# A change to a kernel

A Trainium2 kernel in raw Bass. Each change is traced through the code before it is run; then its result is given, and at the end why.

## The inputs

From the reference program:

~~~python
D_MODEL = 2048
BATCH = 1
SEQ = 256
DEPTH = 2
CTX_LEN = 256
GRID_W = 64
N_EVEN = (DEPTH + 1) // 2
N_ODD = DEPTH // 2
ADA_CHUNKS = 6
NORM_EPS = 1e-6
A_WIDTH = D_MODEL // 2
A_HEAD_DIM = 64
A_HEADS = A_WIDTH // (2 * A_HEAD_DIM)
ROPE_BASE = 10000.0
Q_BLOCK = 128
B_WIDTH = D_MODEL - A_WIDTH
B_HEAD_DIM = 64
B_HEADS = B_WIDTH // B_HEAD_DIM
DECAY_LORA = 64
ICLR_LORA = 64
GATE_LORA = 160
GN_EPS = 64e-5
B_COLS = 3 * B_WIDTH + 2 * DECAY_LORA + 2 * ICLR_LORA + GATE_LORA
IN_COLS = 3 * A_WIDTH + B_COLS
CONV_WIDTH = 31
CONV_CH = D_MODEL
D_FF = 4 * D_MODEL
kernel_name = 'hybrid_diffattn_rwkv7_conformer_dit'
~~~

The reference program's inputs, by name, type and shape:

~~~text
x: float32 [1, 256, 2048]
c: float32 [1, 2048]
ctx: float32 [1, 256, 2048]
c_ctx: float32 [2048]
ada_w: float32 [2, 2048, 12288]
ada_b: float32 [2, 12288]
norm1_g: float32 [2, 2048]
norm2_g: float32 [2, 2048]
mlp_w1: float32 [2, 2048, 8192]
mlp_w2: float32 [2, 8192, 2048]
mix_in_w: float32 [1, 2048, 6560]
mix_out_w: float32 [1, 2048, 2048]
q_norm_g: float32 [1, 64]
k_norm_g: float32 [1, 64]
lambda_q1: float32 [1, 64]
lambda_k1: float32 [1, 64]
lambda_q2: float32 [1, 64]
lambda_k2: float32 [1, 64]
subln_g: float32 [1, 128]
shift_mu: float32 [1, 3488]
decay_w0: float32 [1, 2, 1024]
decay_up: float32 [1, 2, 64, 1024]
iclr_a0: float32 [1, 2, 1024]
iclr_up: float32 [1, 2, 64, 1024]
gate_up: float32 [1, 160, 1024]
k_k: float32 [1, 1024]
k_a: float32 [1, 1024]
r_k: float32 [1, 16, 64]
gn_w: float32 [1, 1024]
gn_b: float32 [1, 1024]
conv_pw1_w: float32 [1, 2048, 4096]
conv_pw1_b: float32 [1, 4096]
conv_dw_w: float32 [1, 31, 2048]
conv_dw_b: float32 [1, 2048]
conv_ln_g: float32 [1, 2048]
conv_ln_b: float32 [1, 2048]
conv_pw2_w: float32 [1, 2048, 2048]
conv_pw2_b: float32 [1, 2048]
~~~

## The kernel

This version passes the check below. Parts that the changes do not touch are left out, as marked.

~~~python
from contextlib import ExitStack
import itertools
import numpy as np
import concourse.bass as bass
from concourse import mybir
ALU = mybir.AluOpType
ACT = mybir.ActivationFunctionType
F32 = mybir.dt.float32
F32R = mybir.dt.float32r
AX_X = mybir.AxisListType.X
P = 128
D = 2048
# ... lines 13 to 16 left out
NB = 512
# ... lines 18 to 20 left out
HEADS = 8
HD = 64
# ... lines 23 to 68 left out
        t = t.reshape(2, P, HD).transpose(1, 0, 2)
        t = np.repeat(t[:, :, None], 2, 2).reshape(P, 2 * 2 * HD)
        return np.concatenate([t, t], 1)
    c["cos"], c["sin"] = lay(cos), lay(sin)
    return {k: np.ascontiguousarray(v, np.float32) for k, v in c.items()}
class Steps:
    def __init__(self, eng, sem):
        self.eng, self.sem, self.base, self.n = eng, sem, 0, 0
    def inc(self, ins):
        ins.then_inc(self.sem, 1)
        self.n += 1
    def wait(self):
        self.eng.wait_ge(self.sem, self.base + self.n)
    def link(self, ins):
        self.inc(ins)
        self.wait()
    def enter(self, i, per):
        self.start, self.per = self.base + self.n, per
        self.base, self.n = i * per + self.start, 0
    def leave(self, trips):
        assert self.n == self.per, ("steps per iteration", self.n)
        self.base, self.n = self.start + trips * self.per, 0
def rows_of(v):
    return v.rearrange("(j p) -> j p", p=P)
P0 = dict(n1g0=0, n1g1=16, n2g0=32, n2g1=48, dwb=64, lng=80, lnb=96)
P0_ROWS = 112
P1 = dict(pw1b=0, mu=32, a0=60, kk=76, ka=84, rk=92, gnw=100, gnb=108)
P1_ROWS = 116
(C_MR, C_MK, C_MV, C_A0, C_A1, C_KK, C_KA, C_RK, C_GW, C_GB) = range(10)
C_HR, C_OR, C_OKA = 10, 13, 16
C_N = 17
# ... lines 100 to 110 stand in the diff
    def __init__(self, reg, off):
        self.reg, self.off = reg, off
    def n(self, per, c=0):
        return self.reg * per + (self.off * per + c)
    def ds(self, n, first=0):
        return bass.ds(self.reg * n + (self.off * n + first), n)
    def next(self):
        return Pass(self.reg, self.off + 1)
    def last(self):
        return Pass(self.reg, self.off - 1)
def rwkv_memory(nc):
    t = {}
    with ExitStack() as s:
        def sb(name, *shape, dt=F32):
            t[name] = s.enter_context(nc.sbuf_tensor("rw_" + name, list(shape), dt))
        sb("smask", P, 2, 4 * P)
        sb("lmask", P, LEVELS, 2, HB)
        sb("tri", P, 2, P + 1)
        sb("blk", P, P)
        sb("table", P, HEADS, C_N)
        sb("cur", P, C_N)
        sb("gn", P, 2)
        sb("bv", P, SEQ)
        sb("rkv", P, 3, 2, SEQ + 2)
        sb("wup", P, 2, P)
        sb("aup", P, P)
        sb("gup", P, 2, P)
        sb("al", P, TOK)
        sb("th", P, 2, TOK)
        sb("sg", P, 2, SEQ)
        sb("r", P, SEQ)
# ... lines 142 to 190 left out
def build_trunk(nc, a, out):
    with ExitStack() as top:
# ... lines 193 to 239 left out
            with ExitStack() as t:
                diag = sb(t, "diag", [P, DIAG_SLOTS, PE_F, P])
            xa = sb(s, "xa", [P, KT, 2, SEQ], F32R)
            xa_hi, xa_lo = xa[:, :, 0, :], xa[:, :, 1, :]
            rdiag = sb(s, "rdiag", [P, 2, P])
            with ExitStack() as t:
                hT_hi = sb(t, "hT_hi", [P, KT, SEQ], F32R)
                hT_lo = sb(t, "hT_lo", [P, KT, SEQ], F32R)
                late = sb(t, "late", [P, NB])
            lpiece = [line[:, 2, :], line[:, 3, :], late[:, :]]
            lacc, lrow = line[:, 0:2, :], rdiag[:, 0, :]
            with ExitStack() as t:
                gpad = sb(t, "gpad", [P, KT, SEQ + 2 * PADW])
                cu = sb(t, "cu", [P, KT, SEQ])
        rw, at = rwkv_memory(nc)
        stage = hbuf[:, 0, :].rearrange("p (b n) -> p b n", n=NB)
        turn = hbuf[:, 1, 0:2 * NB].rearrange("p (s n) -> p s n", n=NB)
        table = lambda n: hbuf[:, 1, 2 * NB + n * P:2 * NB + (n + 1) * P].rearrange("p (t d) -> p t d", d=HD)
        cos_k, sin_k, cos_q, sin_q = table(0), table(1), table(2), table(3)
        gain_k, gain_q = table(4)[:, 0, :], table(4)[:, 1, :]
        head_k = hbuf[:, 1, 0:4 * P].rearrange("p (t n) -> p t n", n=P)
        head_q = hbuf[:, 1, 4 * P:6 * P].rearrange("p (t n) -> p t n", n=P)
        lq = hbuf[:, 1, 2 * NB + 5 * P:2 * NB + 7 * P].rearrange("p (i d) -> p i d", d=HD)
        turn_ss, turn_std = hbuf[:, 1, 4 * NB - P:4 * NB - P + 16], hbuf[:, 1, 4 * NB - P + 16:4 * NB - P + 32]
        sub, lam = hbuf[:, 1, 4 * NB - P + 32:4 * NB - P + 33], hbuf[:, 1, 4 * NB - P + 40:4 * NB - P + 48]
        raw_in = [sem(f"raw_in{c}") for c in range(NCH)]
        hi_done, lo_done = sem("hi_done"), sem("lo_done")
        pe_chunk = sem("pe_chunk")
        pe_ada = sem("pe_ada")
        ada_part = sem("ada_part")
        ada_st = sem("ada_st")
# ... lines 271 to 277 stand in the diff
        COLS = P0_ROWS + P1_ROWS + 2 * 96
        cst_in, cv_in, rows_in, x_in = sem("cst_in"), sem("cv_in"), sem("rows_in"), sem("x_in")
        init_done, sig_done, s_ready = sem("init_done"), sem("sig_done"), sem("s_ready")
        pt_ps, pt_ok = sem("pt_ps"), sem("pt_ok")
        xt_ok = sem("xt_ok")
        ADA_ORDER = [0, 4, 1, 5, 2, 6, 3, 7]
        mt_ps, cols_ok = sem("mt_ps"), sem("cols_ok")
        norm_std, norm_xn, tr_ps, tr_ts, tr_hi, tr_lo = (sem(n) for n in ("norm_std", "norm_xn", "tr_ps", "tr_ts", "tr_hi", "tr_lo"))
        norm_sq, norm_sum = sem("norm_sq"), sem("norm_sum")
        mix_ev_a, mix_ev_d = sem("mix_ev_a"), sem("mix_ev_d")
        mix_st = [sem(f"mix_st{b}") for b in range(4)]
        dve_s, act_s = sem("dve_steps"), sem("act_steps")
        bar = sem("stage_end")
        gate_in = sem("gate_in")
        out_done = sem("out_done")
        pool_go = sem("pool_go")
        w = {"in": a["mix_in_w"][0], "out": a["mix_out_w"][0], "pw1": a["conv_pw1_w"][0], "pw2": a["conv_pw2_w"][0]}
        def ada_src(layer, col):
            return a["ada_w"][layer].rearrange("(p k) n -> p k n", k=KT)[:, :, bass.ds(col, NB)]
        def weight_src(mat, col, n=NB, row=0):
            return mat[bass.ds(row, D), bass.ds(col, n)].rearrange("(k p) n -> p k n", p=P)
        def send(sp, src, n, before, between=None):
            for c in range(NCH):
                if before is not None:
                    kind, i = before
                    if kind == "product":
                        sp.wait_ge(hi_done, i * 4 + (c + 1))
                        sp.wait_ge(lo_done, i * 4 + (c + 1))
                    else:
                        sp.wait_ge(pe_ada, i * 4 + (c + 1))
                sp.dma_start(raw[:, c, :, 0:n], src[:, c * CHUNK:(c + 1) * CHUNK, :]).then_inc(raw_in[c], 16)
                if between:
                    between(c)
        def send_ada(sp, layer, col, before):
            send(sp, ada_src(layer, col), NB, before)
# ... lines 313 to 328 left out
        def act_ada(act, layer, col, q, slot, stored, acc):
            act.wait_ge(pe_ada, q * 4 + 4)
            act.wait_ge(ada_st, stored)
            nc.scalar.activation(part[:, slot, :], ps[:, ADA_ACC[acc], :], ACT.Copy).then_inc(ada_part, 1)
            act.wait_ge(ada_part, q + 1)
            act.dma_start(mod_d[layer, :, bass.ds(col, NB)], part[0:P:32, slot, :]).then_inc(ada_st, 16)
# ... lines 335 to 444 left out
        def act_first_split(act, c):
            act.wait_ge(raw_in[c], ADA_A * 16 + 16)
# ... lines 447 to 503 left out
                n = n0 + i
                act.wait_ge(tr_ts, n + 1)
                nc.scalar.activation(hi(i), tmpa[:, n % 2, :].rearrange("p (a t) -> p a t", a=per), ACT.Copy).then_inc(tr_hi, 1)
        def act_stats(act, q, x, xn, tiles):
            for t in range(tiles):
                ins = nc.scalar.activation(xn[:, t, :], x[:, t, :], ACT.Square, accum_out=small[:, t:t + 1])
            ins.then_inc(norm_sq, 1)
            act.wait_ge(norm_sq, q + 1)
            nc.scalar.activation(small[:, 4:4 + tiles], small[:, 0:tiles], ACT.Sqrt, scale=1.0 / D,
                                 bias=epsc[:, 0:1]).then_inc(norm_std, 1)
        def dve_scale(dve, q, steps, x, xn, tiles):
            dve.wait_ge(norm_std, q + 1)
            steps.link(nc.vector.reciprocal(small[:, 8:8 + tiles], small[:, 4:4 + tiles]))
            for t in range(tiles):
                ins = nc.vector.tensor_scalar(xn[:, t, :], x[:, t, :], small[:, 8 + t:9 + t], None, ALU.mult)
            ins.then_inc(norm_xn, 1)
        def mod_columns(pe, n):
            for m in range(n):
                mm = pe.matmul(ps[:, 6, 32 * m:32 * m + 32], mrow[:, m, :], sel[:, :], start=True, stop=True)
            mm.then_inc(mt_ps, 1)
        def parts_of(layer, chunk):
            return 4 if (layer, chunk) in PARTED else 1
        def load_mod_rows(pool, m, layer, chunk):
            for o in range(2):
                for g in range(parts_of(layer, chunk + o)):
                    r0, col = 32 * g + 16 * o, (chunk + o) * D
                    pool.dma_start(mrow[r0:r0 + 16, m, :], rows_of(mod_d[layer, g, col:col + D])).then_inc(rows_in, 16)
        GATES = [(0, 2), (0, 5), (1, 2), (1, 5)]
        GATE_END = [sum(16 + 16 * parts_of(*x) for x in GATES[:n + 1]) for n in range(4)] + [0]
        def gate_bias(pool, l, c):
            pool.dma_start(gate[:, :], a["ada_b"][l:l + 1, c * D:(c + 1) * D].to_broadcast([P, D])).then_inc(gate_in, 16)
# ... lines 535 to 541 stand in the diff
            eng.wait_ge(bar, 4 * n)
        def mix_bank(m, lane):
            return lane + 4 * (m % 2)
        def mix_out(m):
            if m < 6:
                tts = [2, 3] if m < 2 else [0, 1, 2, 3]
                banks = [0, 2] if m < 2 else [0, 1, 2, 3]
                return [(b, qkv_d[t * P:(t + 1) * P, m * NB:(m + 1) * NB], P, 0) for b, t in zip(banks, tts)]
            res = []
            for j in range(4):
                r0 = (m - 6) * NB + j * P
                rows = min(P, B_COLS - r0)
                t0 = SEQ if m < 8 or r0 >= GL0 else 0
                res.append((j, rwkv_d[r0:r0 + rows, t0:TOK], rows, t0))
            return res
        def mix_groups(m):
            g = []
            for b, dst, rows, t0 in mix_out(m):
                if m < 6:
                    t = (2 + b // 2) if m < 2 else b
                    g.append((False, (0, NB), lambda k, t=t: mx_hi[:, k, t * P:(t + 1) * P],
                              lambda k, t=t: mx_lo[:, k, t * P:(t + 1) * P], ps[:, mix_bank(m, b), :], True))
                else:
                    g.append((True, (b * P, (b + 1) * P), lambda k, t0=t0: mx_hi[:, k, t0:TOK],
                              lambda k, t0=t0: mx_lo[:, k, t0:TOK], ps[:, mix_bank(m, b), 0:TOK - t0], True))
            return g
        def evacuated(m, bank):
# ... lines 569 to 582 stand in the diff
                M_STEPS.append(min(M_STEPS[-1] + STEP_RATE[m], ADA_M * KT))
        M_SUM = {}
        for b in range(ADA_M):
            t = next(j for j in range(len(M_STEPS)) if M_STEPS[j] >= (b + 1) * KT) + 1
            while t % NCH not in (1, 2) or t in M_SUM:
                t += 1
            M_SUM[t] = b
        M_INSIDE = M_SUM
        def load_piece(sp, n):
            b, k = divmod(n, KT)
            layer, col = mix_ada(b)
            if n >= M_BUF:
                sp.wait_ge(macc_ok, n - M_BUF + 1)
            sp.dma_start(piece[n % M_BUF], ada_src(layer, col)[:, k, :]).then_inc(piece_in[n % M_BUF], 16)
        def piece_step(dve, n):
            b, k = divmod(n, KT)
            acc, scale = macc[b % 3], s32[:, k, 0:1]
            dve.wait_ge(piece_in[n % M_BUF], 16 * (n // M_BUF + 1))
            if k == 0:
                if b >= 3:
                    dve.wait_ge(mrow_ps, b - 2)
                nc.vector.tensor_scalar(acc, piece[n % M_BUF], scale, None, ALU.mult).then_inc(macc_ok, 1)
            else:
                dve.wait_ge(macc_ok, n)
                nc.vector.scalar_tensor_tensor(out=acc, in0=piece[n % M_BUF], scalar=scale, in1=acc,
                                               op0=ALU.mult, op1=ALU.add).then_inc(macc_ok, 1)
        def sum_rows(pe, m, c, b):
            pe.wait_ge(macc_ok, (b + 1) * KT)
            if m >= 1:
                pe.wait_ge(mix_ev_a, evacuated(m - 1, c - 1))
            pe_partition_sums(pe, mix_bank(m + 1, c - 1), macc[b % 3]).then_inc(mrow_ps, 1)
        def keep_rows(act, m, c, b):
            layer, col = mix_ada(b)
            act.wait_ge(mrow_ps, b + 1)
            act.wait_ge(mrow_st, 16 * b)
            nc.scalar.activation(mline, ps[:, mix_bank(m + 1, c - 1), 0:P], ACT.Copy).then_inc(mrow_ok, 1)
            act.wait_ge(mrow_ok, b + 1)
            store_rows(act, layer, col, mline).then_inc(mrow_st, 16)
# ... lines 621 to 732 left out
            return x.rearrange("p d (o t) -> p d o t", o=1).to_broadcast([P, x.shape[1], n, x.shape[2]])
        def scores_of(c):
            return rw["scl"][:, c - 2, :, :] if LAT[c] else rw["scc"][:, c, :, :]
        def bt(c, inst):
            return scores_of(c)[:, inst, 2 * P:3 * P] if LAT[c] else scores_of(c)[:, inst, P:2 * P]
        flat = lambda n: rw[n][:, :, :, :].rearrange("p d c s -> p (d c s)")
        lora_in = flat("ep").rearrange("p (j s t) -> p j s t", j=2, s=2)
        gate_rows = flat("en")[:, 0:2 * (SEQ + 2)].rearrange("p (s t) -> p s t", s=2)
        def rwkv_pool(pool, first):
            R = rw["rkv"]
            def load_inputs(x):
                pool.wait_ge(rws["v"], x.n(1, 1))
                pool.wait_ge(rws["z_ps"], x.n(2, 2))
                pool.wait_ge(rws["a_ps"], x.n(2, 2))
                pool.sem_inc(pool_go, 1)
                for j, r0 in ((1, AW), (2, 2 * AW)):
                    pool.dma_start(R[:, j, :, 1:SEQ + 1], rwkv_d[x.ds(P, r0), :].rearrange("p (s t) -> p s t", s=2)).then_inc(rws["in"], 16)
                pool.dma_start(R[:, 0, 1, 1:SEQ + 1], rwkv_d[x.ds(P), SEQ:TOK]).then_inc(rws["in"], 16)
                pool.dma_start(rw["wup"][0:HD, :, :], a["decay_up"][0].rearrange("d r n -> r d n")[:, :, x.ds(P)]).then_inc(rws["in"], 16)
                pool.dma_start(rw["aup"][:, :], a["iclr_up"][0].rearrange("d r n -> (d r) n")[:, x.ds(P)]).then_inc(rws["in"], 16)
                pool.dma_start(rw["wup"][HD:HD + 1, :, :], a["decay_w0"][:, :, x.ds(P)]).then_inc(rws["in"], 16)
            def load_gate_up(x):
                pool.wait_ge(rws["g_ps"], x.n(1, 1))
                pool.sem_inc(pool_go, 1)
                pool.dma_start(rw["gup"][:, 0, :], a["gate_up"][0, 0:P, x.ds(P)]).then_inc(rws["gin"], 16)
                pool.dma_start(rw["gup"][0:32, 1, :], a["gate_up"][0, P:GATE, x.ds(P)]).then_inc(rws["gin"], 16)
            if first:
                load_inputs(Pass(0, 0))
                return
            stage_end(pool, 2)
            with pool.Fori(0, HEADS - 1) as i:
# ... lines 764 to 770 stand in the diff
            for j, r0 in enumerate((WL0, AL0)):
                act.dma_start(lora_in[:, j, :, 1:SEQ + 1], rwkv_d[r0:r0 + P, :].rearrange("p (s t) -> p s t", s=2)).then_inc(rws["lora"], 16)
            act.dma_start(gate_rows[:, 0, 1:SEQ + 1], rwkv_d[GL0:GL0 + P, SEQ:TOK]).then_inc(rws["lora"], 16)
            act.dma_start(gate_rows[0:32, 1, 1:SEQ + 1], rwkv_d[GL0 + P:GL0 + GATE, SEQ:TOK]).then_inc(rws["lora"], 16)
        def act_lora_squash(act):
            W = rws
            act.wait_ge(W["init"], 1)
            nc.scalar.activation(rw["th"][:, 0, :], rw["t12"][:, 0, :], ACT.Tanh).then_inc(W["cst2"], 1)
            act.wait_ge(W["cst2"], 1)
            act.dma_start(rw["th"][0:HD, 1, :], rw["th"][HD:P, 0, :]).then_inc(W["th"], 16)
            act.wait_ge(W["init"], 2)
            nc.scalar.activation(rw["sg"][:, 0, :], rw["t12"][:, 1, 0:SEQ], ACT.Sigmoid).then_inc(W["cst2"], 1)
            nc.scalar.activation(rw["sg"][0:32, 1, :], rw["t12"][0:32, 1, SEQ:TOK], ACT.Sigmoid).then_inc(W["cst2"], 1)
        def act_constant_loads(act):
            for n in ("tri", "blk", "smask", "lmask"):
                t = rw[n]
                dst = t[:, :] if n == "blk" else (t[:, :, :, :] if n == "lmask" else t[:, :, :])
                src = a[n]
                if n == "smask" or n == "tri":
                    src = src.rearrange("p (d n) -> p d n", d=2)
                if n == "lmask":
                    src = src.rearrange("p (l d n) -> p l d n", l=LEVELS, d=2)
                act.dma_start(dst, src).then_inc(rws["cst"], 16)
        def rwkv_act(act, steps, attention):
            W = rws
            four = lambda b: ps[:, b, :].rearrange("p (t s) -> p t s", t=4)
            def rates(x):
                act.wait_ge(W["k"], x.n(1, 1))
                nc.scalar.activation(rw["t12"][:, 0, :], rw["k"][:, :], ACT.Square, scale=rw["cur"][:, C_KK:C_KK + 1]).then_inc(W["sq"], 1)
                for d in range(2):
                    act.wait_ge(W["a_ps"], x.n(2, d + 3))
                    nc.scalar.activation(rw["a"][:, d, :], ps[:, prep_bank(x, d), :], ACT.Sigmoid,
# ... lines 803 to 1242 left out
        def rwkv_pe(pe, attention):
            W = rws
            R = rw
            half = lambda h: slice(h * HD, (h + 1) * HD)
            def rates(x, bank_free):
                pe.wait_ge(W["in"], x.n(96, 96))
                bank_free()
                for d in range(2):
                    pe.matmul(ps[:, prep_bank(x, d), :], R["aup"][half(d), :], R["al"][half(d), :], start=True, stop=True).then_inc(W["a_ps"], 1)
# ... lines 1252 to 1284 left out
            def scores(x, c, first):
# ... lines 1286 to 1290 left out
                for inst in range(4):
# ... lines 1292 to 1296 left out
                    rhs = R["kx"][half(h), d, t, :, :] if LAT[c] else R["kx"][half(h), d, t, 0, :]
                    pe.matmul(ps[:, b, 0:w_], R["bh"][half(h), d, t, :], rhs, start=True, stop=True)
                    pe.matmul(ps[:, b, w_:2 * w_], R["kh"][half(h), d, t, :], rhs, start=True, stop=True).then_inc(W["sc_ps"], 1)
# ... lines 1300 to 1313 left out
            def corners(x, h):
                free_of_scores(x, NTB[h])
                for c in range(4):
                    for d in range(2):
                        t = SCAN[d][c]
                        mm = pe.matmul(ps[late_half(d), NTB[h], c * HB:(c + 1) * HB], R["kx"][half(h), d, t, 0, late_half(d)],
                                       R["bh"][half(h), d, t, own_half(d)], start=(c == 0), stop=True, skip_group_check=True)
# ... lines 1321 to 1417 left out
            def inputs_of(x, c):
                for inst in range(4):
                    d, h = inst // 2, inst % 2
                    mm = pe.matmul(ps[:, RHB[h], d * HD:(d + 1) * HD], bt(c, inst), R["vt"][:, SCAN[d][c], half(h)],
                                   start=(d == 0), stop=(c == 0), skip_group_check=True)
                return mm
            def outputs_of(c):
                for part in range(3):
                    for inst in range(4):
                        d, h = inst // 2, inst % 2
                        t, o = SCAN[d][c], ps[half(h), 2, d * P:(d + 1) * P]
                        l, r = ((R["vt"][:, t, half(h)], R["scl"][:, c - 2, inst, 3 * P:4 * P]),
                                (R["sp"][half(h), (c - 1) % 2, d, :], R["kx"][half(h), d, t, 1, :]),
# ... lines 1431 to 1433 left out
            def scan(x, last):
# ... lines 1435 to 1437 left out
                for c in range(4):
                    if c:
                        pe.wait_ge(W["sp"], x.n(3, c))
                        for inst in range(4):
                            d, h = inst // 2, inst % 2
                            mm = pe.matmul(ps[:, RHB[h], d * HD:(d + 1) * HD], R["kx"][half(h), d, SCAN[d][c], 0, :], R["sp"][half(h), (c - 1) % 2, d, :],
# ... lines 1444 to 1470 left out
                    if c < 3:
                        for inst in range(4):
                            d, h = inst // 2, inst % 2
                            t, o = SCAN[d][c], ps[half(h), 3, d * HD:(d + 1) * HD]
                            pe.matmul(o, R["kht"][:, d, t, half(h)], R["vt"][:, t, half(h)], start=True, stop=False)
                            mm = pe.matmul(o, R["bht"][:, d, t, half(h)], R["u"][:, inst, :], start=False, stop=True)
# ... lines 1477 to 1527 left out
        B_OFF = Q_ALL
# ... lines 1529 to 1540 left out
        MROW_LOADS = sum(parts_of(l, c + o) for l, c in ((0, 3), (1, 0)) for o in range(2))
# ... lines 1542 to 1563 left out
        def late_step(dve, n):
# ... lines 1565 to 1567 left out
            if k == 0:
                if b >= 2:
                    dve.wait_ge(mrow_ps, ADA_M + b - 1)
# ... lines 1571 to 1575 left out
        def late_sum(pe, m, b):
# ... lines 1577 to 1583 left out
            else:
                pe.wait_ge(res_ps, 4 * i + 5)
            if b:
                pe.wait_ge(mrow_ok, ADA_M + b)
            pe_partition_sums(pe, L_BANK[k], lacc[:, b % 2, :]).then_inc(mrow_ps, 1)
        def late_rows(act, m, b):
            act.wait_ge(mrow_ps, ADA_M + b + 1)
            if b:
                act.wait_ge(mrow_st, 16 * (ADA_M + b))
            nc.scalar.activation(lrow, ps[:, L_BANK[m % 8], 0:P], ACT.Copy).then_inc(mrow_ok, 1)
            act.wait_ge(mrow_ok, ADA_M + b + 1)
            store_rows(act, 1, 2 * D + b * NB, lrow).then_inc(mrow_st, 16)
        def sync_rest(sp):
            src = lambda m: ("product", m - 1)
            for e in range(4):
                send(sp, weight_src(w["out"], e * NB), NB, src(M_OUT + e) if e else ("ada", Q_ALL - 1))
            def mlp(l, m0):
                for i in range(Q4):
                    for k in range(8):
                        m = 8 * i + k
                        s_w = weight_src(a["mlp_w1"][l], i * D + k * NB) if k < 4 else weight_src(a["mlp_w2"][l], (k - 4) * NB, NB, i * D)
                        send(sp, s_w, NB, src(m0 + m))
            mlp(0, M_MLP0)
            for n in range(8):
                send(sp, weight_src(w["pw1"], n // 2 * NB + n % 2 * D), NB, src(M_PW1 + n))
            for n in range(4):
                send(sp, weight_src(w["pw2"], n * NB), NB, src(M_PW2 + n))
            mlp(1, M_MLP1)
            for k in range(4):
                sp.wait_ge(res_add, 36 + k + 1)
                sp.dma_start(out[0, :, k * NB:(k + 1) * NB].rearrange("(t p) n -> p t n", p=P), hbuf[:, :, k * NB:(k + 1) * NB]).then_inc(out_done, 16)
# ... lines 1615 to 1621 stand in the diff
            pool.dma_start(hbuf[:, :, :], a["x"][0].rearrange("(t p) d -> p t d", p=P)).then_inc(rest_in, 16)
            pool.wait_ge(mrow_zero, 1)
            load_mod_rows(pool, 0, 0, 3)
            load_mod_rows(pool, 1, 1, 0)
            for j, (n, (l, c)) in enumerate(((4, (0, 5)), (20, (1, 2)), (24, (1, 5)))):
                pool.wait_ge(res_add, n)
                if n == 4:
                    pool.wait_ge(mt_ps, 1)
                    for b in range(L_BUF):
                        load_late(pool, b)
                if n == 20:
                    pool.wait_ge(mrow_st, 16 * (ADA_M + ADA_L))
                gate_bias(pool, l, c)
                for g in range(parts_of(l, c)):
                    gate_part(pool, j + 1, l, c, g)
                if n == 4:
                    for b in range(L_BUF, ADA_L * KT):
                        load_late(pool, b)
                if n == 20:
                    for k in range(4):
                        pool.dma_start(line[0:1, k, :], a["conv_pw2_b"][:, k * NB:(k + 1) * NB]).then_inc(rest_in, 16)
                    pool.wait_ge(tr_ps, TR1 + 8)
                    for o in range(2):
                        pool.dma_start(rdiag[16 * o:16 * o + 16, 0, :], rows_of(mod_d[1, 0, (3 + o) * D:(4 + o) * D])).then_inc(rows_in, 16)
        def act_rest(act, steps):
            stage_end(act, 3)
            def rows_high(c):
                if c < 4:
                    nc.scalar.activation(xa_hi[:, 4 * c:4 * c + 4, :], yT[:, 4 * c:4 * c + 4, :], ACT.Copy).then_inc(ysp_hi, 1)
            rows_high(0)
            act_split(act, M_OUT, M_OUT + B_OFF, NB, lambda c: rows_high(c + 1))
# ... lines 1653 to 1723 left out
        def dve_rest(dve, steps):
# ... lines 1725 to 1756 left out
            def norm(q, tr0, o, m):
                if q == 2:
                    dve.wait_ge(mrow_st, 16 * (ADA_M + ADA_L))
# ... lines 1760 to 1879 left out
        def pe_rest(pe):
# ... lines 1881 to 1903 left out
            def mlp(m0, abase, rbase, tr0):
                for i in range(Q4):
                    for k in range(8):
                        r = 8 * i + k
                        def rows_kept(r=r):
                            if m0 == M_MLP0 and sum(1 for x in L_SUM if x < r):
                                pe.wait_ge(mrow_ok, ADA_M + sum(1 for x in L_SUM if x < r))
# ... lines 1911 to 1935 left out
            pe.wait_ge(mrow_ok, ADA_M + ADA_L)
# ... lines 1937 to 1982 left out
                if n == 1:
                    pe.wait_ge(rows_in, 16 * 19 + 16 * (MROW_LOADS + 2))
                    pe.matmul(ps[:, 6, 0:32], rdiag[0:32, 0, :], sel[0:32, :], start=True, stop=True).then_inc(mt_ps, 1)
            norm(3, TR2)
            mlp(M_MLP1, 16, 24, TR2)
        block = top.enter_context(nc.Block())
        @block.sync
        def _(sp):
            sp.dma_start(cvec[:, 0, :], a["c"].rearrange("a (p k) -> p (a k)", k=KT)).then_inc(cv_in, 16)
            sp.dma_start(cvec[:, 1, :], a["c_ctx"].rearrange("(p k) -> p k", k=KT)).then_inc(cv_in, 16)
            sp.dma_start(ident[:, :], a["ident"]).then_inc(cst_in, 16)
            sp.dma_start(sel[:, :], a["sel"]).then_inc(cst_in, 16)
            sp.dma_start(x4[:, 0:2, :], a["ctx"][0].rearrange("(t p) d -> p t d", p=P)).then_inc(x_in, 16)
            sp.dma_start(x4[:, 2:4, :], a["x"][0].rearrange("(t p) d -> p t d", p=P)).then_inc(x_in, 16)
            for q in range(ADA_A):
                send_ada(sp, 0, ADA_ORDER[q] * NB, ("ada", q - 1) if q else None)
            for m in range(MIX_M):
                n = min(NB, IN_COLS - m * NB)
                def pieces(c, m=m):
                    if m == 1 and c == 0:
                        sp.wait_ge(tr_lo, 16)
                        sp.wait_ge(col_ps, ADA_A)
                        sp.wait_ge(pt_ok, 1)
                        for k in range(M_BUF):
                            load_piece(sp, k)
                    elif m > 1:
                        t = 4 * (m - 2) + c
                        for k in range(M_STEPS[t] + M_BUF, min(M_STEPS[t + 1] + M_BUF, ADA_M * KT)):
                            load_piece(sp, k)
                send(sp, weight_src(w["in"], m * NB, n), n, ("product", m - 1) if m else ("ada", ADA_A - 1), pieces)
            for k in range(M_STEPS[4 * (MIX_M - 2)] + M_BUF, ADA_M * KT):
# ... lines 2014 to 2022 stand in the diff
            pool.wait_ge(init_done, 1)
            rows = [(0, "n1g0", a["norm1_g"][0]), (0, "n1g1", a["norm1_g"][1]), (0, "n2g0", a["norm2_g"][0]),
                    (0, "n2g1", a["norm2_g"][1]), (0, "dwb", a["conv_dw_b"][0]), (0, "lng", a["conv_ln_g"][0]),
                    (0, "lnb", a["conv_ln_b"][0]), (1, "pw1b", a["conv_pw1_b"][0]),
                    (1, "mu", a["shift_mu"][0, 0:27 * P]), (1, "a0", a["iclr_a0"][0].rearrange("d n -> (d n)")),
                    (1, "kk", a["k_k"][0]), (1, "ka", a["k_a"][0]), (1, "rk", a["r_k"][0].rearrange("h n -> (h n)")),
                    (1, "gnw", a["gn_w"][0]), (1, "gnb", a["gn_b"][0])]
            for t, name, v in rows:
                r0 = (P0 if t == 0 else P1)[name]
                pool.dma_start(prow[t][r0:r0 + v.shape[0] // P, :], rows_of(v)).then_inc(rows_in, 16)
            pool.dma_start(prow[1][P1["mu"] + 27:P1["mu"] + 28, 0:32], a["shift_mu"][0:1, 27 * P:B_COLS]).then_inc(rows_in, 16)
            pool.dma_start(dwr, a["conv_dw_w"][0]).then_inc(rows_in, 16)
            for l in range(2):
                pool.dma_start(brow[l][0:96, :], rows_of(a["ada_b"][l])).then_inc(rows_in, 16)
            for src, dst in ((a["cos"], cos_k), (a["sin"], sin_k)):
                pool.dma_start(dst, src.rearrange("p (a n) -> p a n", a=4)[:, 0:2, 0:HD]).then_inc(at_cst, 16)
            pool.dma_start(gain_k, a["k_norm_g"].to_broadcast([P, HD])).then_inc(at_cst, 16)
            pool.dma_start(gain_q, a["q_norm_g"].to_broadcast([P, HD])).then_inc(at_cst, 16)
            for i, n in enumerate(("lambda_q1", "lambda_k1", "lambda_q2", "lambda_k2")):
                pool.dma_start(lq[:, i, :], a[n].to_broadcast([P, HD])).then_inc(at_cst, 16)
            pool.dma_start(sub, a["subln_g"].rearrange("a p -> p a")).then_inc(at_cst, 16)
            for n, (m, banks) in enumerate(TURNS):
                pool.wait_ge(at_rp, n + 1)
                for b, dst, rows, t0 in mix_out(m):
                    if b in banks:
                        pool.dma_start(dst, stage[:, b, :]).then_inc(turn_st, 16)
            pool.wait_ge(turn_st, 32 * len(TURNS))
            pool.wait_ge(at_rp, 7)
            pool.dma_start(head_k, qkv_d[:, AW:AW + P].rearrange("(t p) n -> p t n", p=P)).then_inc(at_head_in, 16)
            pool.dma_start(head_q, qkv_d[SEQ:TOK, 0:P].rearrange("(t p) n -> p t n", p=P)).then_inc(at_head_in, 16)
            for b in range(4):
# ... lines 2054 to 2066 left out
        def _(act):
# ... lines 2068 to 2073 left out
            for q in range(ADA_A):
# ... lines 2075 to 2097 left out
            for m in range(MIX_M):
                if m + 1 < MIX_M:
                    act_split(act, m + 1, ADA_A + m + 1, min(NB, IN_COLS - (m + 1) * NB), lambda c, m=m: rows_at(m, c))
# ... lines 2101 to 2136 left out
            def squares(i):
                act.wait_ge(at_o, i + 1)
                for t in range(2):
                    steps.inc(nc.scalar.activation(A["junk"][:, t, :], ps[:, 5, t * P:(t + 1) * P], ACT.Square,
                                                   accum_out=A["st"][:, 40 + t:41 + t]))
            def root(i):
                steps.wait()
                if i:
                    act.wait_ge(at_on, i)
                nc.scalar.activation(A["st"][:, 46:48], A["st"][:, 40:42], ACT.Sqrt, scale=1.0 / P, bias=epsc[:, 0:1]).then_inc(at_std2, 1)
                act.wait_ge(at_std2, i + 1)
            def attention(first_rates, first_decays, first_exponentials):
                keys(0)
                for n in range(HEADS + 1):
                    if n < HEADS:
                        exponentials(n, (0, 1, 2))
                    if n:
                        first_turned(n - 1)
                    if n == HEADS:
                        first_decays()
                    if n < HEADS:
                        exponentials(n, (3,))
                    if n:
                        squares(n - 1)
                    if n + 1 < HEADS:
                        keys(n + 1)
                    if n:
                        root(n - 1)
                    if n == 5:
                        act_lora_squash(act)
                    elif n == 3:
# ... lines 2168 to 2175 stand in the diff
            act_rest(act, steps)
        @block.vector
        def _(dve):
            steps = Steps(dve, dve_s)
            steps.inc(nc.vector.memset(s32[:, :, :], 0.0))
            steps.inc(nc.vector.memset(ones[:, :], 1.0))
            steps.inc(nc.vector.memset(epsc[:, 0:1], NORM_EPS))
            steps.inc(nc.vector.memset(epsc[:, 1:2], GN_EPS))
            steps.link(nc.vector.memset(hbuf[:, 0, 0:4 * P], 0.0))
            nc.vector.memset(small[:, :], 0.0).then_inc(init_done, 1)
            dve.wait_ge(sig_done, 1)
            dve.wait_ge(cv_in, 32)
            for i in range(2):
                nc.vector.tensor_tensor(s32[:, :, i], cvec[:, i, :], cvec[:, 2 + i, :], ALU.mult).then_inc(s_ready, 1)
            dve.wait_ge(s_ready, 2)
            steps.inc(nc.vector.tensor_tensor(cvec[:, 3, :], cvec[:, 0, :], cvec[:, 2, :], ALU.mult))
            dve_scale(dve, 0, steps, x4, xn4, 4)
            dve.wait_ge(pt_ps, 1)
            steps.inc(nc.vector.tensor_copy(pcol[:, 0, 0:P0_ROWS], ps[:, 6, 0:P0_ROWS]))
            steps.inc(nc.vector.tensor_copy(pcol[:, 1, 0:P1_ROWS], ps[:, 6, P0_ROWS:P0_ROWS + P1_ROWS]))
            steps.inc(nc.vector.tensor_copy(bcol[:, :, :], ps[:, 6, P0_ROWS + P1_ROWS:COLS].rearrange("p (l c) -> p l c", l=2)))
            steps.link(nc.vector.tensor_copy(dwc[:, :, :], ps[:, 7, 0:KT * TAPS].rearrange("p (k t) -> p k t", t=TAPS)))
            nc.vector.tensor_copy(small[:, 31:32], small[:, 30:31]).then_inc(pt_ok, 1)
            dve_first_copies(dve, 0, 10)
            dve_first_columns(dve, steps, 0)
            dve_first_modulate(dve, 0, 4)
            dve_first_copies(dve, 10, 16)
            for p in (1, 2):
                dve_first_columns(dve, steps, p)
                dve_first_modulate(dve, 4 * p, 4 * p + 4)
            dve_split_chunk(dve, 0, 0)
# ... lines 2207 to 2311 left out
        def _(pe):
# ... lines 2313 to 2315 left out
            for q in range(ADA_A):
# ... lines 2317 to 2334 left out
            pe_ada_columns(pe, ADA_A - 1)
            for m in range(MIX_M):
                gs = mix_groups(m)
                banks = [b for b, *_ in mix_out(m)]
                def bank_free(g, m=m, banks=banks):
# ... lines 2340 to 2343 left out
                    elif m == 1:
                        pe.wait_ge(ada_part, ADA_A)
# ... lines 2346 to 2351 left out
                def activations(c, m=m):
                    if 4 * m + c in M_INSIDE:
                        sum_rows(pe, m, c, M_INSIDE[4 * m + c])
                    if m == 0:
                        pe.wait_ge(tr_hi, 4 * c + 4)
                        pe.wait_ge(tr_lo, 4 * c + 4)
                pe_product(pe, m, gs, activations, bank_free)
            stage_end(pe, 1)
            A = at
            def turned(i):
                if i == 0:
                    pe.wait_ge(at_head_in, 32)
                elif i < 4:
                    pe.wait_ge(at_qk_in, 32)
                else:
                    pe.wait_ge(at_head_in, 80)
                k, q = (head_k, head_q) if i == 0 else (A["k"][:, :, i * P:(i + 1) * P], A["q"][:, :, i * P:(i + 1) * P])
                if i >= 2:
                    pe.wait_ge(at_pT_a, i - 1)
                    pe.wait_ge(at_pT_d, i - 1)
                for t in range(4):
                    tr = pe.transpose(ps[:, 0, t * P:(t + 1) * P], k[:, t, :], ident[:, :])
                tr.then_inc(at_tp, 1)
                for t in range(2):
                    tr = pe.transpose(ps[:, 1, t * P:(t + 1) * P], q[:, t, :], ident[:, :])
                tr.then_inc(at_tp, 1)
            def scores(i):
                pe.wait_ge(at_kT, i + 1)
                pe.wait_ge(at_qT, i + 1)
                if i:
                    pe.wait_ge(at_e, i * 4)
# ... lines 2383 to 2389 stand in the diff
                    pe.wait_ge(at_p, i * 2 + (t + 1))
                    for k in range(4):
                        tr = pe.transpose(ps[:, k // 2, (k % 2) * SEQ + t * P:(k % 2) * SEQ + (t + 1) * P],
                                          A["p"][:, t, k * P:(k + 1) * P], ident[:, :])
                tr.then_inc(at_pt, 1)
            def values(i):
                pe.wait_ge(at_pT_a, i + 1)
                pe.wait_ge(at_pT_d, i + 1)
                pe.wait_ge(at_v_in, 16)
                if i:
                    pe.wait_ge(at_y, i)
                for t in range(2):
                    for k in range(4):
                        mm = pe.matmul(ps[:, 5, t * P:(t + 1) * P], A["pT"][:, k, t * P:(t + 1) * P], A["v"][:, k, i * P:(i + 1) * P],
                                       start=(k == 0), stop=(k == 3))
                mm.then_inc(at_o, 1)
            def outputs_turned(i):
                pe.wait_ge(at_on, i + 1)
                for t in range(2):
                    tr = pe.transpose(ps[:, 5, SEQ + t * P:SEQ + (t + 1) * P], A["on"][:, t, :], ident[:, :])
                tr.then_inc(at_ot, 1)
            def attention(first_rates, first_decays, first_norm):
                turned(0)
                for n in range(HEADS + 1):
                    if n < HEADS:
                        scores(n)
                    if n >= 2:
# ... lines 2417 to 2435 stand in the diff
                outputs_turned(HEADS - 1)
            rwkv_pe(pe, attention)
            pe_rest(pe)
_INS = ['x', 'c', 'ctx', 'c_ctx', 'ada_w', 'ada_b', 'norm1_g', 'norm2_g', 'mlp_w1', 'mlp_w2', 'mix_in_w', 'mix_out_w',
        'q_norm_g', 'k_norm_g', 'lambda_q1', 'lambda_k1', 'lambda_q2', 'lambda_k2', 'subln_g', 'shift_mu',
        'decay_w0', 'decay_up', 'iclr_a0', 'iclr_up', 'gate_up', 'k_k', 'k_a', 'r_k', 'gn_w', 'gn_b',
        'conv_pw1_w', 'conv_pw1_b', 'conv_dw_w', 'conv_dw_b', 'conv_ln_g', 'conv_ln_b', 'conv_pw2_w', 'conv_pw2_b']
def kernel(**inputs):
    import concourse.bacc as _bacc
    from concourse.bass_utils import run_bass_kernel_spmd as _run
    nc = _bacc.Bacc("TRN2", target_bir_lowering=False, num_devices=1)
    arrays, aps = {}, {}
    for name, v in [(n, inputs[n]) for n in _INS] + list(shape_constants().items()):
        v = np.ascontiguousarray(v)
        arrays[f"in_{name}_dram"] = v
        aps[name] = nc.dram_tensor(f"in_{name}_dram", v.shape, mybir.dt.from_np(v.dtype), kind="ExternalInput").ap()
    out = nc.dram_tensor("out_0_dram", (1, SEQ, D), F32, kind="ExternalOutput").ap()
    build_trunk(nc, aps, out)
    r = _run(nc, [arrays], core_ids=[0])
    return r.results[0]["out_0_dram"]
~~~

## The check

Each version is built for the chip and then run in the instruction-level simulator with its race detector on. The run must end, and the outputs must be finite and agree with the reference within bounds. A version can fail by a data race, a semaphore race, a deadlock, NaN or inf, wrong values, a read of memory that it has not written, or a refusal by the build. The simulator fills memory that was never written with NaN and refuses most reads of bytes that still belong to an earlier tile. The race detector takes semaphore waits and drains, with what follows from them, as order. Queue order serves between TensorE's matmuls and transposes, except in the row-tile case below; on another engine it does not order a compute instruction's write after an earlier compute instruction's read, whatever the distance. It also counts as data races, when nothing orders them, two engines on one PSUM bank and 32-partition quadrant, reads included; two matmuls from different row tiles of one tiling mode into one bank and quadrant; and two Pool instructions in which different Q7 cores both read or both write the same 16 partitions, the cores being counted from each operand's start partition. A wait on an engine's compute instruction covers its earlier compute instructions. Most reads of SBUF or PSUM bytes last written under another tensor's name are refused, padding included.

## Change 1, to the kernel above

~~~diff
--- before.py
+++ after.py
@@ -100,11 +100,11 @@
 PE_F = 5
 DIAG_SLOTS = 6
 MIX_M = 13
-ADA_A, ADA_T = 8, 1
-ADA_M, M_BUF = 16, 6
+ADA_A, ADA_T = 8, 4
+ADA_M, M_BUF = 20, 6
 ADA_L, L_BUF = 16, 3
 Q_AT = ADA_A
-Q_ALL = Q_AT + ADA_T * HEADS
+Q_ALL = Q_AT + ADA_T
 SCAN = [[0, 1, 2, 3], [1, 0, 3, 2]]
 RW_DVE = 36
 class Pass:
@@ -271,7 +271,7 @@
         col_ps = sem("col_ps")
         piece_in = [sem(f"piece_in{b}") for b in range(M_BUF)]
         mrow_zero = sem("mrow_zero")
-        PARTED = [(0, 2), (0, 3)]
+        PARTED = [(0, 3)]
         late_in = [sem(f"late_in{b}") for b in range(L_BUF)]
         MIX_STEPS = ADA_M * KT
         macc_ok, mrow_ps, mrow_ok, mrow_st = sem("macc_ok"), sem("mrow_ps"), sem("mrow_ok"), sem("mrow_st")
@@ -535,7 +535,7 @@
         def gate_part(pool, n, l, c, g):
             pool.wait_ge(gate_in, GATE_END[n - 1] + (g + 1) * 16)
             if n == 0:
-                pool.wait_ge(ada_st, 16 * 4)
+                pool.wait_ge(mrow_st, 16 * ADA_M)
             pool.dma_start(gate[:, :], mod_d[l, g:g + 1, c * D:(c + 1) * D].to_broadcast([P, D]), accum_op=ALU.add).then_inc(gate_in, 16)
         def stage_end(eng, n):
             eng.drain().then_inc(bar, 1)
@@ -569,14 +569,16 @@
             mine = 0 if bank < 2 else 2
             return sum(1 for n in range(m + 1) for b, *_ in mix_out(n) if mine <= b < mine + 2 and (n < m or b <= bank))
         def mix_ada(b):
-            return (0, (16 + b) * NB) if b < 8 else (1, (b - 8) * NB)
+            if b < 8:
+                return 0, (16 + b) * NB
+            return (1, (b - 8) * NB) if b < 16 else (0, (b - 8) * NB)
         def pe_partition_sums(pe, bank, acc):
             for g in range(4):
                 mm = pe.matmul(ps[32 * g:32 * g + 32, bank, 0:P], ones[:, 0:32], acc[:, g * P:(g + 1) * P], start=True, stop=True)
             return mm
         def store_rows(act, layer, col, rows):
             return act.dma_start(mod_d[layer, 0, col:col + NB].rearrange("(g n) -> g n", g=4), rows[0:P:32, :])
-        STEP_RATE = [3, 1, 7, 4, 4, 8, 3, 3, 7, 7, 7, 8, 8]
+        STEP_RATE = [3, 1, 8, 6, 6, 9, 8, 8, 8, 8, 9, 9, 0]
         M_STEPS = [0]
         for m in range(MIX_M):
             for c in range(NCH):
@@ -764,7 +766,7 @@
                 load_inputs(Pass(i, 1))
                 load_gate_up(Pass(i, 0))
             gate_bias(pool, 0, 2)
-            for g in range(4):
+            for g in range(parts_of(0, 2)):
                 gate_part(pool, 0, 0, 2, g)
             load_gate_up(Pass(0, HEADS - 1))
         def act_lora_loads(act):
@@ -1615,7 +1617,7 @@
             sp.wait_ge(out_done, 64)
         def pool_rest(pool):
             stage_end(pool, 3)
-            pool.wait_ge(ada_st, 16 * HEADS)
+            pool.wait_ge(ada_st, 16 * ADA_T)
             pool.wait_ge(mrow_st, 16 * ADA_M)
             pool.wait_ge(ysp_hi, 4)
             pool.wait_ge(ysp_lo, 4)
@@ -2014,9 +2016,8 @@
                 load_piece(sp, k)
             sp.wait_ge(hi_done, 4 * MIX_M)
             sp.wait_ge(lo_done, 4 * MIX_M)
-            with sp.Fori(0, HEADS) as i:
-                q = i + Q_AT
-                send_ada(sp, 0, i * NB + Q_AT * NB, ("ada", q - 1))
+            for i in range(ADA_T):
+                send_ada(sp, 0, (16 - ADA_T + i) * NB, ("ada", Q_AT + i - 1))
             sync_rest(sp)
         @block.gpsimd
         def _(pool):
@@ -2168,8 +2169,9 @@
                         act_constant_loads(act)
                     if n == HEADS:
                         first_exponentials()
-                    if n < HEADS:
-                        act_ada(act, 0, (n + Q_AT) * NB, n + Q_AT, 0, n * 16, 0)
+                    if n < HEADS and n % 2:
+                        i = n // 2
+                        act_ada(act, 0, (16 - ADA_T + i) * NB, i + Q_AT, 0, i * 16, 0)
                     if n == HEADS - 1:
                         first_rates()
             rwkv_act(act, steps, attention)
@@ -2383,7 +2385,8 @@
                 for n, (h, t) in enumerate([(0, 0), (0, 1), (1, 0), (1, 1)]):
                     pe.matmul(ps[:, SC_BANKS[n], :], A["qT"][h * HD:(h + 1) * HD, t * P:(t + 1) * P],
                               A["kT"][h * HD:(h + 1) * HD, :], start=True, stop=True).then_inc(at_sc, 1)
-            def weights(i, c):
+            def weights(n, half):
+                i, c = n // 2, 2 * (n % 2) + half
                 pe_ada_chunk(pe, i + Q_AT, i + (Q_AT + MIX_M), c, 0, i + Q_AT)
             def maps_turned(i):
                 for t in range(2):
@@ -2417,19 +2420,16 @@
                         outputs_turned(n - 2)
                     if n < HEADS:
                         weights(n, 0)
-                        weights(n, 1)
                     if n:
                         maps_turned(n - 1)
                     if n < HEADS:
-                        weights(n, 2)
+                        weights(n, 1)
                     if n == HEADS:
                         first_decays()
                     if n:
                         values(n - 1)
                     if n + 1 < HEADS:
                         turned(n + 1)
-                    if n < HEADS:
-                        weights(n, 3)
                     if n == HEADS - 1:
                         first_rates()
                 first_norm()
~~~

### Trace

1. The diff in order.
- `ADA_T` 1→4, `ADA_M` 16→20, `Q_ALL` = `Q_AT + ADA_T`, so 16→12.
- `PARTED` drops (0,2).
- `gate_part` n == 0 waits `mrow_st` 16·20 instead of `ada_st` 64.
- `mix_ada` gains b = 16..19.
- `STEP_RATE` is new, so `M_STEPS` and `M_SUM` change.
- The gate loop uses `parts_of(0, 2)`.
- `pool_rest` waits `ada_st` 16·4.
- SP: a Python loop of 4 `send_ada` replaces a Fori of 8.
- ACT: `act_ada` runs on odd n only.
- PE: `weights(n, half)` covers two of the four chunks per head.

2. Column coverage. D = 2048 is four blocks of 512. Layer 0 has 24 blocks. `ADA_A` covers 0..7. The attention part covers (16−4+i), so 12..15, chunk 3. `mix_ada` gives 16..23 for b < 8 and, for b = 16..19, `(b - 8)`, so 8..11, chunk 2. Layer 1 gets 0..7 from b = 8..15, and `late_rows` starts at 2·D. Every block is written once.

3. Partial rows. `act_ada` stores `part[0:P:32]` to all four rows of `mod_d`, now only for chunk 3, and (0,3) stays in `PARTED`. `store_rows` writes row 0, and chunk 2 now has one part. Are rows 1..3 of chunk 2, now unwritten, read anywhere printed? The gate loop reads `g:g + 1` for g = 0 only. `load_mod_rows` starts at chunks (0,3) and (1,0). `MROW_LOADS` = 4+1+1+1 = 7 as before. Closed. `piece_step` scales by `s32[:, k, 0:1]`, the latent column, which is the one a latent gate needs.

4. `GATE_END` becomes [32, 64, 96, 128, 0]. `gate_part` n = 0, g = 0 waits `gate_in` 16, the bias DMA's full count, before its accumulate. For n = 1 it waits 32+16 after its own bias. The values follow the issued DMAs: bias 16, one part 16.

5. `M_STEPS` at product ends: 12, 16, 48, 72, 96, 132, 164, 196, 228, 260, 296, 320 (capped), 320. Inside product 11: 305, 314, 320, 320. All 320 pieces are stepped by index 47.

6. `M_SUM`, run by hand with t % 4 in (1, 2): b0→9, b1→13, b2→14, b3→17, b4→21, b5→22, b6→25, b7→26, b8→29, b9→30, b10→33, b11→34, b12→37, b13→38, b14→41, b15→42, b16→45, b17→46, b18→49, b19→50. All are below 52, so all 20 sums are reached by `activations`. With the old rates, b14 fell at 49 and b15 at 50, so product 12 carried two sums before as well, on the same lanes. Their banks are `mix_bank(13, 0)` = 4 and 5, while product 12 writes 0..3, and `sum_rows` waits for `mix_ev_a` of product 11.

7. Can the three `macc` buffers close a cycle? Block b's first piece waits `mrow_ps` b−2. Early: b3, piece 48, slot 12, needs the sum at 9. Middle: b11, piece 176, slot 29, needs the sum at 29. Last: b19, piece 304, slot 44 (296..304), needs b16's sum at PE slot 45, one slot ahead. PE slot 45 is product 11 chunk 1. ACT splits product m+1 in iteration m, and the matching VectorE half appears to pair with it. The VectorE loop is left out. On that pairing, chunk 1 of product 11 was split in slot 41. The sum also needs `macc_ok` 272, reached in slot 41, and product 10's ACT evacuation, which does not need this VectorE step. No printed line makes PE slot 45 need VectorE past slot 44.

8. Can SP loading stall the pieces? `piece[n % 6]` waits `macc_ok` n−5. SP slot t+8 loads `M_STEPS[t] + 6` up to `M_STEPS[t+1] + 5`. VectorE slot t with rate 9 needs up to `M_STEPS[t] + 8`, so it relies on SP slot t+8, whose send needs `lo_done` for product m+1 chunk c. Rates above 6 (7 and 8) already required that split to precede the seventh piece, so 9 brings no new dependency if the pieces stay together. At the end, product 12 chunk 3 loads up to piece 301, and the trailing loop takes 302..319 before SP waits on `hi_done`. VectorE at slot 44 finds piece 304 after `macc_ok` 299, which pieces 296..298 supply.

9. SP and raw buffers. The loads for i = 0..3 wait ("ada", 7), 8, 9, 10. The PE raw index is i+21, after 8+13 loads, so the `raw_in` counts stay contiguous. `sync_rest` waits ("ada", 11), `pe_ada` 44+c+1, total 48. `B_OFF` = 12 puts the next product at load 25, which is 8+13+4. Integer `bass.ds` operands are already used in the first phase.

10. PE order. n = 0: chunks 0, 1; n = 1: chunks 2, 3, with i = 0. n = 7: i = 3, chunks 2, 3. The accumulation group stays open across `values`, `turned`, `scores` and `outputs_turned`. Could `scores` overwrite the accumulator's bank? `SC_BANKS` and `ADA_ACC` are left out. In the old order `scores(n + 1)` followed chunk 3 with no printed wait on `ada_part`, while ACT still had to read the accumulator, so sharing would already have been unordered. The printed writes of `turned`, maps and values use banks 0, 1 and 5; `turned` and `values` already sat inside the open group, so 0, 1 and 5 are not the accumulator.

11. ACT. At n = 1, 3, 5, 7, `act_ada` waits `pe_ada` (i+8)·4+4, and the chunks end within PE's same n. Before it, `keys(n + 1)` needs `turned(n + 1)`. PE's next group at n = 2i+2 passes i+1+Q_AT, matching ACT's count after n = 2i+1. `ada_st` waits are 0, 16, 32, 48, so slot 0 of `part` is rewritten only after the store landed. The final 64 matches `pool_rest`.

12. Gate read order. Each row store waits `mrow_st` 16·b first, so increments are serial, and 320 means all twenty have landed. Late stores follow stage 3, which Pool enters after `gate_part`. No other increment can meet this wait. The Trainium skill's DMA page says that only the full completion count shows landed data, and this wait has it.

13. Late counts use `ADA_M`, `MIX_STEPS` and their sums, so the 20 propagates through every printed use. `bank_free` and the ACT row schedule are partly left out, and no verdict rests on them.

14. Weighing. No printed line yields a fault. The riskiest new accesses are b19's first write into `macc[1]`, closed by `mrow_ps` ≥ 17 with PE slot 45 reachable, and Pool's read of chunk 2, closed by `mrow_st` ≥ 320. The remaining risk is a hidden count or loop order, chiefly as a deadlock. The forecast is a pass.

Verdict before the run: it passes the check (chance of passing: 84 in 100).

### Result

The version passed the check. It also gave the right result on a Trainium2 chip.

## Why change 1 passed

A near version deadlocked:

~~~text
DeadlockException: Deadlock detected!
simulate(): machine quiescent with 7 timeline(s) still parked — deadlock:
  Core 0: PL waits for ACT, ACT waits for PL.
  The program has branches, so an instruction said to be still to come may never run.
  Core 0: PL is stuck at I-2046 (DMACopy, kernel.py:539): mrow_st (Sem124) is 304 and must be >= 320. ACT I-4227 (DMACopy, kernel.py:580) would add 16, but comes 103 instructions after I-4062, where ACT is stuck; 15 more instructions would add to it.
[cut]
~~~

From that version to this one:

~~~diff
--- before.py
+++ after.py
@@ -579,5 +579,5 @@
         def store_rows(act, layer, col, rows):
             return act.dma_start(mod_d[layer, 0, col:col + NB].rearrange("(g n) -> g n", g=4), rows[0:P:32, :])
-        STEP_RATE = [3, 1, 7, 5, 5, 9, 8, 8, 8, 8, 8, 8, 8]
+        STEP_RATE = [3, 1, 8, 6, 6, 9, 8, 8, 8, 8, 9, 9, 0]
         M_STEPS = [0]
         for m in range(MIX_M):
~~~

The fragile place is the slot search for row sums. `while t % NCH not in (1, 2) or t in M_SUM` pushes a taken slot onward, and PE calls `activations` only for slots 0..51. From slot 9 that leaves 22 usable slots, 9, 10, 13, 14 up to 49, 50, for 20 sums.

With `STEP_RATE = [3, 1, 8, 6, 6, 9, 8, 8, 8, 8, 9, 9, 0]` only 10 and 18 are skipped. `M_STEPS[20]` is 96, so b5 gets slot 22, b18 gets 49 and b19 gets 50, the last usable one.

In the near version `M_STEPS[20]` is 84. Block 5 is complete only at index 22, so it falls to 25. Slot 22 is lost, and every usable slot from 25 on is occupied. b18 takes 50 and b19 moves to 53, beyond the loop. Its sum is never emitted.

The message fits: `mrow_st` stops at 304 = 16·19 while `gate_part` waits for 320. The named store and 15 more make 16, the count of `ADA_L`, so likely all are late stores, behind the point where ACT waits for Pool. The rule comes from the code; the message confirms it. The ACT loop that calls `keep_rows` is left out.

The trace in hindsight. The forecast was right. Step 6 decided it: its slots recount correctly, b18→49 and b19→50, all below 52, from the totals in step 5. The recount of steps 4, 7, 8 and 9 gives the same numbers, among them 272 reached in slot 41, piece 301 as product 12's last load, and `pe_ada` 48. Step 14 names b19's first write and the wait for 320, but not that b19 occupies the final usable slot, where the near version broke. Step 7 rested on a guessed VectorE pairing, and step 10 inferred around the left-out `SC_BANKS` and `ADA_ACC`; step 13 said so for `bank_free`. The pass settles the hidden-count and deadlock doubt for this version, and in the simulator the bank doubt; the chip run gave right values.

To carry over. When a change adds blocks or alters rates in a schedule that assigns each block a unique slot, compute every slot including displaced ones, and check that the last lies inside the loop that emits it before trusting a wait for the full count.
